# A change to a kernel

A Trainium2 kernel in raw Bass. Each change is traced through the code before it is run; then its result is given, and at the end why.

## The inputs

From the reference program:

~~~python
D_MODEL = 1024
BATCH = 1
SEQ = 256
DEPTH = 1
MIX_WIDTH = D_MODEL
HEAD_DIM = 64
ATTN_WIDTH = MIX_WIDTH // 2
GMLP_WIDTH = MIX_WIDTH - ATTN_WIDTH
N_ATTN_HEADS = ATTN_WIDTH // HEAD_DIM
N_GMLP_HEADS = GMLP_WIDTH // HEAD_DIM
GMLP_HEAD_DIM = GMLP_WIDTH // N_GMLP_HEADS
IN_PROJ_WIDTH = 3 * ATTN_WIDTH + 2 * GMLP_WIDTH
MOBA_BLOCK = 256
MOBA_TOPK = 3
Q_CHUNK = 32
GMLP_CHUNK = 128
D_FF = 2816
ROPE_THETA = 10000.0
NORM_EPS = 1e-6
N_MOD = 9
NEG_INF = -1e30
_first_inputs = first_inputs
_narrow_inputs = first_inputs
DEPTH_2 = 2
GRID_W = 64
CTX_LEN = 256
RMS_EPS = 1e-6
GN_EPS = 1e-6
NA_HEADS = 8
NA_HEAD_DIM = 64
NA_WIDTH = NA_HEADS * NA_HEAD_DIM
WIN_R = 8
WIN_C = 16
HY_WIDTH = D_MODEL - NA_WIDTH
HY_BANDS = 8
HY_EMB = 1 + 2 * HY_BANDS
HY_ORDER = 64
HY_TARGET = 1e-2
HY_FAST_PCT = 0.3
HY_SLOW_PCT = 1.5
EVEN_IN = 3 * NA_WIDTH + 3 * HY_WIDTH
EVEN_CAT = NA_WIDTH + HY_WIDTH
RET_HEADS = 4
RET_KEY_DIM = D_MODEL // RET_HEADS
RET_VAL_DIM = 2 * RET_KEY_DIM
def setup_inputs(seed=0):
    out = dict(first_inputs(seed))
    for name, value in second_inputs(seed + 1).items():
        if name != "x":
            out[name + "_2"] = value
    return out
def setup_inputs(seed=0):
    import zlib
    import numpy as np
    out = dict(_drawn_inputs(seed))
    spreads = {}
    factors = {'gmlp_ln_g': 3.032,
     'gmlp_ln_b': 2.913,
     'ctx_2': 24.954,
     'c_ctx_2': 15.047,
     'b_mod_2': 8.0,
     'norm_gain_2': 8.0,
     'na_q_gain_2': 64.0,
     'na_k_gain_2': 64.0,
     'na_rpb_2': 64.0,
     'hy_conv_b_2': 8.0,
     'hy_fw1_2': 8.0,
     'hy_fb1_2': 8.0,
     'hy_fw2_2': 7.957,
     'hy_fb2_2': 8.0,
     'hy_fw3_2': 7.97,
     'hy_fb3_2': 8.0,
     'hy_fw4_2': 7.992,
     'hy_freq_2': 8.0,
     'ret_logit_f_2': 43.832,
     'ret_logit_b_2': 43.352,
     'ret_in_2': 6.721,
     'ret_out_2': 6.771}
    for name, (base, spread) in spreads.items():
        noise = np.random.default_rng([zlib.crc32(name.encode()), seed]).standard_normal(out[name].shape)
        drawn = base * np.exp(spread * noise) if base else spread * noise
        out[name] = jnp.asarray(drawn.astype(out[name].dtype))
    for name, factor in factors.items():
        out[name] = (out[name] * factor).astype(out[name].dtype)
    return out
~~~

## The kernel

This version passes the check below. Parts that the changes do not touch are left out, as marked.

~~~python
from contextlib import ExitStack
import numpy as np
import concourse.bass as bass
from concourse import mybir
P = 128
D = 1024
SEQ = 256
N_FF = 2816
KD = D // P
KF = N_FF // P
EPS = 1e-6
F32 = mybir.dt.float32
# ... lines 13 to 16 left out
BLK = 2048
DBLK = 11 * P
CREDIT = 2
# ... lines 20 to 31 left out
PHASES = [
# ... lines 33 to 39 left out
    ("l1_in", "m", 24, 512), ("l1_out", "r", 8, 256),
    ("l1_gu2", "t", 22, 256), ("l1_down2", "d", 16, 256),
]
BASE, INFO = {}, {}
_at = 0
for _n, _m, _b, _t in PHASES:
    BASE[_n] = _at
# ... lines 47 to 90 left out
L1_IN = "qqqqkkkkvvvvvvvvgggggggg"
def l1_kept(b):
    return ("g_kept", b - 15) if L1_IN[b] == "g" else ("l1_kept", b + 1)
# ... lines 94 to 108 left out
READS = {"b1_gu1": "b1_0", "b1_in": "b1_1", "b1_out": "merge", "b1_gu2": "b1_2", "l0_gu1": "l0_0", "l0_in": "l0_1",
         "l0_gu2": "l0_2", "l1_gu1": "l1_0", "l1_in": "l1_1", "l1_gu2": "l1_2"}
def two_blocks(nc, x_t, ctx_t, vec, w_t, w_d, w_ada, emb_t, fw1, fw23, fw4, window, dft, rope1, sgu_w, sgu_b,
# ... lines 112 to 125 left out
    raw = sb("raw", [P, 2, BLK])
    whi = sb("whi", [P, 2, BLK], F32R)
    wlo = sb("wlo", [P, 2, BLK], F32R)
# ... lines 129 to 203 left out
    sem = Sems()
    with ExitStack() as ctx:
# ... lines 206 to 222 left out
        def size_of(n):
            for p in ORDER:
                if BASE[p] <= n < BASE[p] + INFO[p][1]:
                    return DBLK if INFO[p][0] == "d" else BLK
            return 0
        @block.sync
        def _(sp):
# ... lines 230 to 237 left out
            def load_b1_in():
                base = BASE["b1_in"]
                first = sum(INFO[p][1] for p in ORDER[:ORDER.index("b1_in")] if INFO[p][0] != "d")
                for b, (kind, x) in enumerate(B1_IN):
                    n = base + b
                    sp.wait_ge(sem["lo_ready"], n - 2 + CREDIT + 1)
# ... lines 244 to 250 left out
            def load_l0_in():
                base = BASE["l0_in"]
                first = sum(INFO[p][1] for p in ORDER[:ORDER.index("l0_in")] if INFO[p][0] != "d")
                for b, (kind, x) in enumerate(L0_IN):
                    n = base + b
                    sp.wait_ge(sem["lo_ready"], n - 2 + CREDIT + 1)
# ... lines 257 to 265 left out
            def load_l1_in():
                base = BASE["l1_in"]
                first = sum(INFO[p][1] for p in ORDER[:ORDER.index("l1_in")] if INFO[p][0] != "d")
                for b in range(len(L1_IN)):
                    n = base + b
                    sp.wait_ge(sem["lo_ready"], n - 2 + CREDIT + 1)
# ... lines 272 to 279 left out
            def load(name):
# ... lines 281 to 286 left out
                if name == "l1_in":
# ... lines 288 to 290 left out
                base = BASE[name]
                size = DBLK if mode == "d" else BLK
                src = w_d if mode == "d" else w_t
                first = sum(INFO[p][1] for p in ORDER[:ORDER.index(name)] if (INFO[p][0] == "d") == (mode == "d"))
                rate = ADA_RATE.get(name, 0)
                def weights(j, u):
                    sp.wait_ge(sem["lo_ready"], j * 2 + (base + u - 2 + CREDIT + 1))
# ... lines 298 to 327 left out
        def _(pool):
            pool.memset(ones[:], 1.0).then_inc(sem["ones_ready"], 1)
            pool.sem_inc(sem["square_used"], CREDIT)
            def sum_squares(name):
                r, base, k = NORMS[name]
                tokens = 256 if name in ("b1_1", "b1_2", "final", "l1_2") else 512
                i = SUMMED_NORMS.index(name)
                pool.wait_ge(sem["square_ready"], base + 1)
                pool.memset(SUM[:, 0:tokens], 0.0).then_inc(sem["sum_zero"], 1)
                pool.wait_ge(sem["sum_zero"], i + 1)
                for c in range(k - 1):
                    pool.wait_ge(sem["square_ready"], base + c + 1)
                    pool.wait_ge(sem["square_used"], base + c + CREDIT)
                    pool.tensor_tensor(SUM[:, 0:tokens], SUM[:, 0:tokens], SQ[:, c % 2, 0:tokens], ALU.add)\
                        .then_inc(sem["square_used"], 1)
            pool.sem_inc(sem["h_lo"], CREDIT)
            def second_lo(name):
                n = BASE[name] + 1
                size = size_of(n)
                pool.wait_ge(sem["hi_ready"], n + 1)
                pool.wait_ge(sem["lo_ready"], n + CREDIT)
                for q in range(4):
                    part = slice(size // 4 * q, size // 4 * (q + 1))
                    ins = pool.tensor_tensor(wlo[:, n % 2, part], raw[:, n % 2, part], whi[:, n % 2, part].bitcast(F32), ALU.subtract)
                ins.then_inc(sem["lo_ready"], 1)
            def hidden_lo(name):
                tokens = INFO[name][2]
                k = FFNS.index(name) * KF
                with pool.Fori(0, KF // 2) as j:
                    for u in range(2):
                        pool.wait_ge(sem["h_hi"], j * 2 + (k + u + 1))
                        pool.tensor_tensor(Hl[:, bass.ds(j * 2 + u, 1), 0:tokens], TMP[:, u:u + 1, 0:tokens],
                                           Hh[:, bass.ds(j * 2 + u, 1), 0:tokens].bitcast(F32), ALU.subtract)\
                            .then_inc(sem["h_lo"], 1)
            pool.wait_ge(sem["filter_done"], 1)
            pool.dma_start(spectrum_dram, HF[:]).then_inc(sem["spectrum_out"], 16)
            pool.wait_ge(sem["spectrum_out"], 16)
            hidden_lo("b1_gu1")
            sum_squares("b1_1")
            second_lo("b1_in")
            def block_lo(n):
                pool.wait_ge(sem["hi_ready"], n + 1)
                for q in range(4):
                    part = slice(512 * q, 512 * q + 512)
                    ins = pool.tensor_tensor(wlo[:, n % 2, part], raw[:, n % 2, part], whi[:, n % 2, part].bitcast(F32), ALU.subtract)
                ins.then_inc(sem["lo_ready"], 1)
            block_lo(BASE["b1_in"] + 2)
            pool.wait_ge(sem["mix1_in"], 96)
            pool.affine_select(out=SW[:, :, :], in_=SW[:, :, :], pattern=[[0, HEADS], [1, P]], compare_op=ALU.is_ge, fill=0.0,
                               base=0, channel_multiplier=-1).then_inc(sem["sgu_w_ready"], 1)
            for n in range(BASE["b1_in"] + 3, BASE["b1_in"] + 12):
                block_lo(n)
            sum_squares("b1_2")
            second_lo("b1_gu2")
            hidden_lo("b1_gu2")
            sum_squares("final")
            second_lo("l0_gu1")
            hidden_lo("l0_gu1")
            sum_squares("l0_1")
            second_lo("l0_in")
            base = BASE["l0_in"]
            def bias_load(h):
                if h >= 2:
                    pool.wait_ge(sem["lat_biased"], h - 1)
                pool.dma_start(NB[:, h % 2, :], na_bias[h]).then_inc(sem[f"na_bias{h % 2}"], 16)
            def bias_scale(h):
                pool.wait_ge(sem[f"na_bias{h % 2}"], 16 * (h // 2 + 1))
                pool.tensor_scalar(NB[:, h % 2, :], NB[:, h % 2, :], 8.0, None, ALU.mult).then_inc(sem["bias_ready"], 1)
            pool.wait_ge(sem["pe_block"], CREDIT + base)
            bias_load(0)
            bias_load(1)
            for i in range(1, HALVES):
                if i % 2:
                    block_lo(base + 2 + i // 2)
                if i == 1:
                    bias_scale(0)
                    bias_scale(1)
                if i >= 6 and (i - 6) // 2 + 2 < HEADS:
                    (bias_scale if i % 2 else bias_load)((i - 6) // 2 + 2)
            for c in range(6):
                src = AO[:, c, :] if c < 4 else U[:, c, :]
                pool.wait_ge(sem["merged_hi"], c + 1)
                pool.tensor_tensor(Yl8[:, c, :], src, Yh8[:, c, :].bitcast(F32), ALU.subtract).then_inc(sem["merged_lo"], 1)
            sum_squares("l0_2")
            second_lo("l0_gu2")
            hidden_lo("l0_gu2")
            sum_squares("l1_0")
            second_lo("l1_gu1")
# ... lines 416 to 422 stand in the diff
                                       pattern=[[1, 256]], compare_op=ALU.is_ge, fill=0.0, base=-128 * kt,
                                       channel_multiplier=-1).then_inc(sem["dec_cut"], 1)
                    pool.wait_ge(sem["dec_exp"], 4 * h + 2 * kt + 2)
# ... lines 426 to 431 stand in the diff
        @block.scalar
        def _(act):
            def ahead(name, per, evac, defer=False):
                base = BASE[name]
                def body(j, last):
                    for u in range(per):
                        if last:
                            n = base + u + 2 + per * j
                            if size_of(n) and not (defer and u == per - 1):
                                hi_static(n, size_of(n))
                            evac(j, u)
                        else:
                            hi_loop(base + u + 2, j * per, size_of(base))
                            evac(j, u)
                repeat(act, name, per, body)
            def first_two(name):
                for n in (BASE[name], BASE[name] + 1):
                    hi_static(n, size_of(n))
            def second(name):
                hi_static(BASE[name] + 1, size_of(BASE[name] + 1))
            def hi_static(n, size):
                act.wait_ge(sem[f"raw{n % 2}_in"], (n // 2 + 1) * 16)
                act.wait_ge(sem["pe_block"], n - 2 + CREDIT + 1)
                act.activation(whi[:, n % 2, 0:size], raw[:, n % 2, 0:size], ACT.Copy).then_inc(sem["hi_ready"], 1)
            def hi_loop(n, step, size):
                act.wait_ge(sem[f"raw{n % 2}_in"], step * 8 + (n // 2 + 1) * 16)
                act.wait_ge(sem["pe_block"], step + (n - 2 + CREDIT + 1))
                act.activation(whi[:, n % 2, 0:size], raw[:, n % 2, 0:size], ACT.Copy).then_inc(sem["hi_ready"], 1)
            def nothing(j, u):
                pass
            def gate_evac(name):
                tokens = INFO[name][2]
                ev = EVAC[name][1]
                def evac(j, u):
                    act.wait_ge(sem["pe_block"], j * 2 + (BASE[name] + u + CREDIT + 1))
                    act.wait_ge(sem["dve_evac"], j * 2 + (ev + u - 1))
                    act.activation(SQ[:, u, 0:tokens], pg[u][:, 0, 0:tokens], ACT.Silu).then_inc(sem["gate_ready"], 1)
                    act.wait_ge(sem["dve_evac"], j * 2 + (ev + u + 1))
                    act.activation(Hh[:, bass.ds(j * 2 + u, 1), 0:tokens], TMP[:, u:u + 1, 0:tokens], ACT.Copy)\
                        .then_inc(sem["h_hi"], 1)
                return evac
            def norm(name, chunks_of, tokens, shift, post, following=None):
                r, base, k = NORMS[name]
                if name not in SUMMED_NORMS:
                    for c in range(k):
                        if name in X_READY:
                            ready, before, per = X_READY[name]
                            act.wait_ge(sem[ready], before + c // per + 1)
                        act.wait_ge(sem["square_used"], base + c - 1 + CREDIT)
                        act.activation(SQ[:, c % 2, 0:tokens], chunks_of(c), ACT.Square).then_inc(sem["square_ready"], 1)
                if name == "b1_0":
                    first_two("b1_gu1")
                if name == "b1_0":
                    act.preload_act_table(ACT.Sqrt)
                act.wait_ge(sem["square_used"], base + k + CREDIT)
                n = tokens // P
                act.activation(small[:, 16:16 + n], norm_bank(name)[:, 0, 0:n], ACT.Sqrt, bias=small[:, 0:1], scale=1.0 / D)\
                    .then_inc(sem["rms_ready"], 1)
                if following:
                    second(following)
                for c in range(k):
                    act.wait_ge(sem["scaled"], base + c + 1)
                    if post == "in_place":
                        continue
                    for s, cols in streams(tokens):
                        ins = act.activation(Yh8[:, c + post, cols], TMP[:, c % 2, cols], ACT.Identity, bias=shift(c, s)) \
                            if shift else act.activation(Yh8[:, c + post, cols], TMP[:, c % 2, cols], ACT.Copy)
                    ins.then_inc(sem["y_hi"], 1)
            def squares(name):
                mode, _, tokens = INFO[name]
                _, base, _ = NORMS[SUMMED[name]]
                done = EVAC[name][1]
                def evac(j, u):
                    if mode == "d" and u % 2 == 0:
                        return
                    if isinstance(j, int) and u == (3 if mode == "d" else 1):
                        act.preload_act_table(ACT.Sqrt)
                    if mode == "t":
                        m = j * 4 + 2 * u
                        act.wait_ge(sem["dve_evac"], j * 2 + (done + u + 1))
# ... lines 512 to 532 left out
            def ffn(blockname, i, tokens):
                which = ("b1", "l0", "l1").index(blockname)
# ... lines 535 to 541 left out
            def b1_next_hi(b):
                n = BASE["b1_in"] + 2 + b
# ... lines 544 to 629 left out
            def next_hi(b):
                n = BASE["l0_in"] + 2 + b
# ... lines 632 to 679 left out
            for i in range(1, HALVES):
# ... lines 681 to 686 left out
                if i in (2, 4, 8, 11):
                    qk_root((2, 4, 8, 11).index(i))
# ... lines 689 to 713 left out
            norm("l1_1", lambda c: X[:, c, 0:512], 512, lambda c, s: mod(2, 3, c, s), 0, "l1_in")
# ... lines 715 to 741 left out
            def keep_g(k):
                n = BASE["l1_in"] + 16 + k
# ... lines 744 to 749 left out
            for b in range(len(L1_IN)):
                hi_static(BASE["l1_in"] + b + 2, BLK)
# ... lines 752 to 759 left out
                if b in (5, 8, 10, 12):
                    decays((5, 8, 10, 12).index(b))
                if b in (10, 12, 14, 17):
                    ret_square((10, 12, 14, 17).index(b))
                    act.preload_act_table(ACT.Sqrt)
                if b in (11, 13, 15, 18):
                    ret_sqrt((11, 13, 15, 18).index(b))
# ... lines 767 to 773 left out
        def _(pe):
# ... lines 775 to 786 left out
            def product(name):
                mode, blocks, tokens = INFO[name]
                base = BASE[name]
                evac, ebase = EVAC[name]
                if mode == "d":
                    h_before = KF * [f.replace("gu", "down") for f in FFNS].index(name) + CREDIT
                    with pe.Fori(0, blocks // 4) as j:
                        for v in range(2):
                            pe.wait_ge(sem[evac], j * 2 + (ebase + v - 2 + 1))
                            for half in range(2):
                                pe.wait_ge(sem["lo_ready"], j * 4 + (base + 2 * v + half + CREDIT + 1))
# ... lines 798 to 806 left out
                with pe.Fori(0, blocks // 2) as j:
                    for u in range(2):
                        pe.wait_ge(sem[evac], j * 2 + (ebase + u - 2 + 1))
                        pe.wait_ge(sem["lo_ready"], j * 2 + (base + u + CREDIT + 1))
# ... lines 811 to 839 left out
            def turn_back(name, tokens):
                pe.wait_ge(sem["rms_inverse"], wide.index(name) + 1)
# ... lines 842 to 882 left out
            b1_base = BASE["b1_in"]
            def b1_half(i):
# ... lines 885 to 888 left out
                if i % 2 == 0:
                    pe.wait_ge(sem["lo_ready"], n + CREDIT + 1)
# ... lines 891 to 899 left out
            def b1_first_halves():
                pe.wait_ge(sem["lo_ready"], b1_base + CREDIT + 1)
# ... lines 902 to 975 left out
            for i in range(2, B1_HALVES):
# ... lines 977 to 984 left out
                if i in (7, 9, 12, 14):
                    turn_rope((7, 9, 12, 14).index(i))
# ... lines 987 to 1015 left out
            base = BASE["l0_in"]
# ... lines 1017 to 1020 left out
            def half_product(i):
# ... lines 1022 to 1024 left out
                if i % 2 == 0:
                    pe.wait_ge(sem["lo_ready"], n + CREDIT + 1)
# ... lines 1027 to 1038 left out
            def first_halves():
                pe.wait_ge(sem["lo_ready"], base + CREDIT + 1)
# ... lines 1041 to 1142 left out
            for i in range(2, HALVES):
# ... lines 1144 to 1147 left out
                if i in (2, 4, 8, 11):
                    qk_sums((2, 4, 8, 11).index(i))
# ... lines 1150 to 1156 left out
                if i in (9, 10, 12, 13):
                    qk_spread((9, 10, 12, 13).index(i) + 4)
# ... lines 1159 to 1206 left out
            def out_block(n, chunks):
                u = n % 2
                for kt in chunks:
                    if n == BASE["l0_out"]:
# ... lines 1211 to 1220 left out
            pe.wait_ge(sem["lo_ready"], BASE["l0_out"] + CREDIT + 1)
            out_block(BASE["l0_out"], range(4))
            long_conv(1, 1, px[0][:, 1, :])
            out_block(BASE["l0_out"], range(4, 8))
            pe.wait_ge(sem["conv_used"], 4)
            for b in range(1, 4):
                if b >= 2:
                    pe.wait_ge(sem["dve_evac"], EVAC["l0_out"][1] + b - 2 + 1)
                pe.wait_ge(sem["lo_ready"], BASE["l0_out"] + b + CREDIT + 1)
                out_block(BASE["l0_out"] + b, range(8))
# ... lines 1231 to 1233 left out
            l1_base = BASE["l1_in"]
            def l1_block(b):
                n, kind = l1_base + b, L1_IN[b]
# ... lines 1237 to 1240 left out
                pe.wait_ge(sem["lo_ready"], n + CREDIT + 1)
# ... lines 1242 to 1293 left out
            for b in range(len(L1_IN)):
# ... lines 1295 to 1300 left out
                if b in (7, 9, 12, 14):
                    ret_scores((7, 9, 12, 14).index(b))
                if b in (10, 12, 14, 17):
                    ret_values((10, 12, 14, 17).index(b))
                if b in (11, 13, 15, 18):
                    ret_variance((11, 13, 15, 18).index(b))
# ... lines 1307 to 1312 left out
            out_base, out_evac = BASE["l1_out"], EVAC["l1_out"][1]
            for u in range(2):
                s, count = l1_kept(22 + u)
                pe.wait_ge(sem[s], count)
                pe.wait_ge(sem["lo_ready"], out_base + u + CREDIT + 1)
# ... lines 1318 to 1324 left out
            with pe.Fori(0, 3) as j:
                for u in range(2):
                    pe.wait_ge(sem["dve_evac"], j * 2 + (out_evac + u + 1))
                    pe.wait_ge(sem["lo_ready"], j * 2 + (out_base + 2 + u + CREDIT + 1))
# ... lines 1329 to 1331 left out
        def _(dve):
# ... lines 1333 to 1340 left out
            dve.sem_inc(sem["lo_ready"], CREDIT)
            dve.sem_inc(sem["ada_used"], CREDIT)
            def lo_static(n, size):
                dve.wait_ge(sem["hi_ready"], n + 1)
                dve.tensor_tensor(wlo[:, n % 2, 0:size], raw[:, n % 2, 0:size], whi[:, n % 2, 0:size].bitcast(F32), ALU.subtract)\
                    .then_inc(sem["lo_ready"], 1)
            def lo_loop(n, step, size):
                dve.wait_ge(sem["hi_ready"], step + (n + 1))
                dve.tensor_tensor(wlo[:, n % 2, 0:size], raw[:, n % 2, 0:size], whi[:, n % 2, 0:size].bitcast(F32), ALU.subtract)\
                    .then_inc(sem["lo_ready"], 1)
# ... lines 1351 to 1394 left out
            def ahead(name, per, evac, defer=False):
                base = BASE[name]
                for k in range(ADA_MORE.get(name, 0)):
                    unit(0, ADA_BASE[name] + k, 2)
                def body(j, last):
                    for u in range(per):
                        units(name, j * per, u)
                        if last:
                            n = base + u + 2 + per * j
                            if size_of(n) and not (defer and u == per - 1):
                                lo_static(n, size_of(n))
# ... lines 1406 to 1410 left out
            def first_two(name):
                for n in (BASE[name], BASE[name] + 1):
                    lo_static(n, size_of(n))
# ... lines 1414 to 1425 left out
            def resid_evac(name, which, n):
                mode, _, tokens = INFO[name]
                base = BASE[name]
# ... lines 1429 to 1448 left out
            def norm(name, chunks_of, tokens, gain, shift, post, following=None):
# ... lines 1450 to 1452 left out
                dve.wait_ge(sem["rms_spread"], wide.index(name) + 1)
# ... lines 1454 to 1478 left out
                if following:
                    dve.wait_ge(sem["lo_ready"], BASE[following] + 2 + CREDIT)
# ... lines 1481 to 1584 left out
            for i in range(1, B1_HALVES):
# ... lines 1586 to 1594 left out
                if i in (7, 9, 12, 14):
                    rope((7, 9, 12, 14).index(i))
# ... lines 1597 to 1612 left out
            dve.wait_ge(sem["rms_spread"], wide.index("merge") + 1)
# ... lines 1614 to 1628 left out
            dve.wait_ge(sem["lo_ready"], BASE["b1_out"] + 2 + CREDIT)
# ... lines 1630 to 1719 left out
            for i in range(2, HALVES):
# ... lines 1721 to 1730 left out
                if i in (2, 4, 8, 11):
                    qk_inverse((2, 4, 8, 11).index(i))
# ... lines 1733 to 1738 left out
                if i in (9, 10, 12, 13):
                    qk_scale((9, 10, 12, 13).index(i) + 4)
# ... lines 1741 to 1770 left out
            dve.wait_ge(sem["lo_ready"], BASE["l0_out"] + 2 + CREDIT)
# ... lines 1772 to 1775 left out
            norm("l1_1", lambda c: X[:, c, 0:512], 512, lambda c, s: mod(2, 4, c, s), lambda c, s: mod(2, 3, c, s), 0, "l1_in")
# ... lines 1777 to 1781 left out
                dve.tensor_scalar(u1, e, 1.0, None, ALU.add).then_inc(sem["decay_dve"], 1)
                dve.wait_ge(sem["decay_act"], 2)
                link(dve.tensor_scalar(u1, u1, -1.0, None, ALU.add))
                link(dve.tensor_scalar(rate, u1, 0.0, None, ALU.is_equal))
                link(dve.tensor_tensor(u1, u1, rate, ALU.add))
                link(dve.reciprocal(u1, u1))
                link(dve.tensor_tensor(ln, ln, e, ALU.mult))
                link(dve.tensor_tensor(ln, ln, u1, ALU.mult))
                link(dve.tensor_tensor(rate, rate, e, ALU.mult))
                link(dve.tensor_tensor(ln, ln, rate, ALU.add))
                dve.scalar_tensor_tensor(rate, lx, 0.0, ln, ALU.min, ALU.subtract).then_inc(sem["decay_dve"], 1)
            def keep_l1(b):
                n, kind = BASE["l1_in"] + b, L1_IN[b]
                src = pg[n % 2]
                dve.wait_ge(sem["pe_block"], n + CREDIT + 1)
                if kind == "q":
                    ins = dve.tensor_copy(Q3[:, 2 * b:2 * b + 2, :], src[:, :, 0:256])
                elif kind == "k":
                    ins = dve.tensor_scalar(K3[:, 2 * (b - 4):2 * (b - 4) + 2, :], src[:, :, :], 1.0 / 16, None, ALU.mult)
                else:
                    at = 256 * (b - 8)
                    ins = dve.tensor_copy(VN3[:, :, at:at + 256], src[:, :, :].rearrange("p a (b n) -> p (a b) n", n=256))
                ins.then_inc(sem["l1_kept"], 1)
            def rope3(k):
                dve.wait_ge(sem["rot3_turned"], k + 1)
                tmp = SQ[:, 0, :].rearrange("p (b n) -> p b n", n=256)
                qk = Q3[:, 2 * k:2 * k + 2, :] if k < 4 else K3[:, 2 * (k - 4):2 * (k - 4) + 2, 0:256]
                dve.tensor_tensor(tmp, px[1][:, k % 2, :].rearrange("p (b n) -> p b n", n=256), ROPE3[:, 2:4, :], ALU.mult)\
                    .then_inc(sem["rot3_read"], 1)
                link(dve.tensor_tensor(qk, qk, ROPE3[:, 0:2, :], ALU.mult))
                dve.wait_ge(sem["rot3_read"], k + 1)
                dve.tensor_tensor(qk, qk, tmp, ALU.add).then_inc(sem["rot3_done"], 1)
                dve.wait_ge(sem["rot3_done"], k + 1)
            def centre_values(h):
                dve.wait_ge(sem["l1_kept"], 10 + 2 * h)
                mean = small[:, 24:28]
                v = VN3[:, :, 512 * h:512 * h + 512]
                link(dve.tensor_reduce(mean, v, AX.X, ALU.add))
                link(dve.tensor_scalar(mean, mean, -1.0 / 512, None, ALU.mult))
                for tt in range(4):
                    ins = dve.tensor_scalar(v[:, tt, :], v[:, tt, :], small[:, 24 + tt:25 + tt], None, ALU.add)
                ins.then_inc(sem["v_centred"], 1)
                dve.wait_ge(sem["v_centred"], h + 1)
            def masked_scores(h):
                dve.wait_ge(sem["dec_cut"], 4 * h + 4)
                if h:
                    dve.wait_ge(sem["ret_masked"], h)
                link(dve.tensor_tensor(DEC[:, 0:2, :], TMP[:, 0, :].rearrange("p (a n) -> p a n", n=256),
                                       TMP[:, 1, :].rearrange("p (a n) -> p a n", n=256), ALU.add))
                dve.wait_ge(sem["dec_ctx"], 4 * h + 4)
                dve.tensor_tensor(DEC[:, 2:4, :], DEC[:, 2:4, :], RS[:, :].rearrange("p (a n) -> p a n", n=256), ALU.add)\
                    .then_inc(sem["dec_summed"], 1)
                dve.wait_ge(sem["dec_summed"], h + 1)
                dve.wait_ge(sem["ret_scores"], h + 1)
                if h >= 2:
                    dve.wait_ge(sem["ret_out"], h - 1)
                dve.tensor_tensor(SM(h), px[0][:, :, :].rearrange("p a (b n) -> p (a b) n", n=256), DEC[:, :, :], ALU.mult)\
                    .then_inc(sem["ret_masked"], 1)
            def square_sum(h):
                dve.wait_ge(sem["ret_sq"], h + 1)
                if h:
                    dve.wait_ge(sem["ret_var"], h)
                link(dve.tensor_tensor(SQ[:, 0, :], SQ[:, 0, :], SQ[:, 1, :], ALU.add))
                dve.tensor_tensor(VS[:, :], SQ[:, 0, 0:256], SQ[:, 0, 256:512], ALU.add).then_inc(sem["ret_summed"], 1)
            def normalise(h):
                dve.wait_ge(sem["ret_root"], h + 1)
                link(dve.reciprocal(RT[:, :], RT[:, :]))
                dve.tensor_tensor(normed(h), px[1][:, :, :].rearrange("p a (b n) -> p (a b) n", n=256),
                                  RT[:, :].unsqueeze(1).broadcast_to([P, 4, 256]), ALU.mult).then_inc(sem["ret_normed"], 1)
            def gate_out(k):
                h, part = k // 2, slice(2 * (k % 2), 2 * (k % 2) + 2)
                dve.wait_ge(sem["g_kept"], k + 1)
                dve.wait_ge(sem["ret_normed"], h + 1)
                g = G3[:, 2 * k:2 * k + 2, :]
                dve.tensor_tensor(g, g, normed(h)[:, part, :], ALU.mult).then_inc(sem["ret_gated"], 1)
            def split_out(k):
                h, part = k // 2, slice(2 * (k % 2), 2 * (k % 2) + 2)
                dve.wait_ge(sem["ret_hi"], k + 1)
                dve.tensor_tensor(OL[:, part, 512 * h + 256:512 * h + 512], G3[:, 2 * k:2 * k + 2, :],
                                  OH[:, 2 * k:2 * k + 2, :].bitcast(F32), ALU.subtract).then_inc(sem["ret_lo"], 1)
# ... lines 1862 to 1868 stand in the diff
                    rope3(b - 1)
                if b in (9, 11, 13, 15):
                    centre_values((9, 11, 13, 15).index(b))
                if b in (7, 9, 12, 14):
                    masked_scores((7, 9, 12, 14).index(b))
                if b in (10, 12, 14, 17):
                    square_sum((10, 12, 14, 17).index(b))
                if b in (11, 13, 15, 18):
                    normalise((11, 13, 15, 18).index(b))
                if b >= 16:
                    gate_out(b - 16)
                if b >= 17:
                    split_out(b - 17)
            split_out(7)
            ahead("l1_out", 2, resid_evac("l1_out", 2, 5), True)
            ffn("l1", 1, 2, 256, 5)
            dve.drain().then_inc(sem["x_final"], 1)
def _t(a):
    return np.ascontiguousarray(a.T.reshape(-1, P, a.shape[0]).transpose(1, 0, 2))
def _tiles(w):
    k, n = w.shape
    return w.reshape(k // P, P, n // 256, 256).transpose(2, 1, 0, 3).reshape(n // 256, P, -1)
def _pairs(w):
    k, n = w.shape
    return w.reshape(k // P, P, 2, n // 256, P).transpose(3, 1, 0, 2, 4).reshape(n // 256, P, -1)
def _deep(w, parts):
    k, n = w.shape
    return w.reshape(parts, k // P // parts, P, n // P, P).transpose(3, 0, 2, 1, 4).reshape(n // P * parts, P, -1)
def _cols(a):
    return np.asarray(a, np.float32).reshape(-1, P).T
def _constants():
    p = np.arange(P)
    ident = np.eye(P, dtype=np.float32)
    rot = {}
    for half in (32, 64):
        r = np.zeros((P, P), np.float32)
        for m in range(P):
            if m % (2 * half) < half:
                r[m + half, m] = -1.0
            else:
                r[m - half, m] = 1.0
        rot[half] = r
    heads = (p[:, None] // 64 == p[None, :] // 64).astype(np.float32)
    consts = np.ascontiguousarray(np.stack([ident, rot[32], heads, rot[64]], 1))
    f32 = np.float32
    inv = np.power(f32(10000.0), -np.arange(32, dtype=f32) / f32(32))
    ang = (np.arange(SEQ, dtype=f32)[None, :] * inv[p % 32][:, None]).astype(np.float64)
    rope1 = np.stack([np.cos(ang), np.sin(ang)], 1).astype(f32)
    inv = np.power(f32(10000.0), -np.arange(64, dtype=f32) / f32(64))
    t = np.arange(SEQ)
    rows = ((t // 64).astype(f32)[None, :] * inv[p % 64][:, None]).astype(np.float64)
    cols = ((t % 64).astype(f32)[None, :] * inv[p % 64][:, None]).astype(np.float64)
    rope2 = np.stack([np.cos(rows), np.cos(cols), np.sin(rows), np.sin(cols)], 1).astype(f32)
    j = np.arange(SEQ)
    ang = 2 * np.pi * (j[None, :] + 0.5) * j[:, None] / 512
    c, s = np.cos(ang), np.sin(ang)
    part = lambda m: m.reshape(2, P, SEQ).transpose(1, 0, 2)
    dft = np.stack([part(c), part(s), part(c.T), part(s.T)], 1).astype(f32)
    a = np.arange(SEQ, dtype=f32)
    tl = np.append(a[:255] * f32(1 / 255), f32(1)).astype(f32)
    w = f32(2 * np.pi) * a / f32(SEQ)
    bw = (np.linspace(1e-4, 7, 8, dtype=f32)[:, None] * w[None, :]).astype(np.float64)
    emb = np.zeros((64, SEQ), f32)
    emb[0], emb[1:9], emb[9:17] = tl, np.cos(bw), -np.sin(bw)
    deltas = np.linspace(np.log(1e-2) / 1.5, np.log(1e-2) / 0.3, 512, dtype=f32)
    win = np.exp(-tl[:, None] * np.abs(deltas)[None, :]).astype(f32).reshape(2, P, 512).transpose(1, 0, 2)
    q = np.arange(SEQ)
    causal = np.where(q[None, :] <= q[:, None], 0.0, NEG).astype(f32).reshape(2, P, SEQ).transpose(1, 0, 2)
    key = (p[:, None, None] + P * np.arange(2)[None, :, None]).astype(f32)
    i = q[None, None, :].astype(f32)
    dist = np.concatenate([np.maximum(i - key, 0), np.maximum(key - i, 0), i + 256 - key, 256 - i + key], 1).astype(f32)
    return {k: np.ascontiguousarray(v) for k, v in dict(
        consts=consts, rope1=rope1, rope2=rope2, dft=dft, emb_t=emb, window=win, causal=causal, dist=dist).items()}
def _na_bias(rpb):
    q = np.arange(SEQ)
    r, c = q // 64, q % 64
    start = np.clip(c - 8, 0, 48)
    inside = (c[None, :] >= start[:, None]) & (c[None, :] < start[:, None] + 16)
    dr = r[None, :] - r[:, None] + 7
    dc = np.where(inside, c[None, :] - c[:, None] + 15, 0)
# ... lines 1949 to 2001 left out
~~~

## The check

Each version is built for the chip and then run in the instruction-level simulator with its race detector on. The run must end, and the outputs must be finite and agree with the reference within bounds. A version can fail by a data race, a semaphore race, a deadlock, NaN or inf, wrong values, a read of memory that it has not written, or a refusal by the build. The simulator fills memory that was never written with NaN and refuses most reads of bytes that still belong to an earlier tile.

## Change 1, to the kernel above

~~~diff
--- before.py
+++ after.py
@@ -416,7 +416,7 @@
             hidden_lo("l1_gu1")
             sum_squares("l1_1")
             second_lo("l1_in")
-            for h in range(4):
+            def decay_cuts(h):
                 for kt in range(2):
                     pool.wait_ge(sem["dec_exp"], 4 * h + 2 * kt + 1)
                     pool.affine_select(out=TMP[:, 0, 256 * kt:256 * kt + 256], in_=TMP[:, 0, 256 * kt:256 * kt + 256],
@@ -426,6 +426,11 @@
                     pool.affine_select(out=TMP[:, 1, 256 * kt:256 * kt + 256], in_=TMP[:, 1, 256 * kt:256 * kt + 256],
                                        pattern=[[-1, 256]], compare_op=ALU.is_ge, fill=0.0, base=128 * kt,
                                        channel_multiplier=1).then_inc(sem["dec_cut"], 1)
+            for b in range(len(L1_IN)):
+                if L1_IN[b + 2:b + 3] in ("k", "v"):
+                    block_lo(BASE["l1_in"] + b + 2)
+                if b in (5, 8, 10, 12):
+                    decay_cuts((5, 8, 10, 12).index(b))
             sum_squares("l1_2")
             second_lo("l1_gu2")
             hidden_lo("l1_gu2")
@@ -1862,7 +1867,8 @@
             for b in range(len(L1_IN)):
                 if b < 16:
                     keep_l1(b)
-                lo_static(BASE["l1_in"] + b + 2, BLK)
+                if L1_IN[b + 2:b + 3] not in ("k", "v"):
+                    lo_static(BASE["l1_in"] + b + 2, BLK)
                 if b == 3:
                     decay_rates()
                 if 1 <= b <= 8:
~~~

### Trace

1. The hunks.
   - Hunk 1: Pool's `for h in range(4)` becomes `decay_cuts(h)`, with the same `TMP`, `dec_exp` and `dec_cut` use.
   - Hunk 2: a Pool loop over 24 values of `b` is added. It calls `block_lo(BASE["l1_in"] + b + 2)` for k and v blocks and the cuts at b = 5, 8, 10, 12. It touches `raw`, `whi`, `wlo`, `hi_ready` and `lo_ready`.
   - Hunk 3: DVE skips `lo_static` for the same blocks.

2. Coverage, with B = BASE["l1_in"]. `L1_IN[4:16]` is k or v, so Pool takes b = 2..13, blocks B+4..B+15. DVE keeps b = 0, 1 (B+2, B+3), b = 14..21 (B+16..B+23) and b = 22, 23. At b = 22 the slice is `""`; the container is a tuple, so `"" in ("k","v")` is False. DVE therefore still splits the first two blocks of the next phase. Each block is split exactly once and the total of increments is unchanged.

3. Operands. `block_lo` runs fp32 subtracts over SBUF slices of 512, four of them covering BLK = 2048. No PSUM is involved, so Pool may run it. Only the last quarter increments. Each Q7 core serves its own partitions, and that increment marks completion of the last instruction; the earlier quarters precede it on the same cores. The helper is defined above its use.

4. Do the cuts deadlock with the splits? Pool at b=5 splits B+7, then waits `dec_exp` up to 4. ACT issues `hi_static(B+7)` before `decays(0)`, the same order. DVE's `masked_scores(0)` at b=7 needs `dec_cut` 4 and block 7, whose split is already behind Pool. At b=12 Pool has split B+14 before `decay_cuts(3)`; the third `masked_scores` at DVE b=12 needs block 12 and `dec_cut` 12, both from earlier Pool work. The body of `decays` is left out, but the printed order shows no cycle.

5. First handoff, DVE block B+3 to Pool block B+4. After the split of B+2, `lo_ready` stands at B+3+CREDIT = B+5. DVE at b=1 runs `keep_l1(1)`, then `lo_static(B+3)`, which waits `hi_ready` B+4. Pool at b=2 runs `block_lo(B+4)`, which waits only `hi_ready` B+5. Does that wait imply that the split of B+3 is done?
   - `hi_static(B+4)` waits `pe_block` at B+4-2+CREDIT+1 = B+5, meaning that PE finished block B+2.
   - PE's block B+2 waits `lo_ready` B+2+CREDIT+1 = B+5, met by the split of B+2.
   - ACT's hi of B+3 precedes its hi of B+4, but that orders ACT only, not DVE's subtraction.
   - The bank reuse of `pg[0]` depends on block 0's keep, which DVE issues before `lo_static(B+3)`.
   Nothing printed makes Pool wait for DVE's split of B+3.

6. Consequence. PE's block B+3 waits `lo_ready` B+3+CREDIT+1 = B+6. DVE's increment for B+3 can meet it, and so can Pool's for B+4. In the second case PE reads `wlo[:, (B+3)%2]` while DVE has not finished writing it. The sync queue's load of B+5 waits the same B+6 and could overwrite `raw` of B+3 still being read. The Trainium skill's overview says that engines run in parallel and synchronise only through semaphores.

7. Is the printed helper guarded elsewhere? `second_lo` has `pool.wait_ge(sem["lo_ready"], n + CREDIT)` before its split, and DVE's `norm` waits `BASE[following] + 2 + CREDIT` after it. Those close the handoffs of blocks B+1 and B+2. `block_lo` has no such wait, and the new loop adds none.

8. Middle trip, b=7: Pool splits B+9 after B+8 on its own queue, so the count is in order there.

9. Second handoff, Pool B+15 to DVE B+16. Pool reaches B+15 only after `decay_cuts(3)`. DVE at b=14 has `keep_l1(14)`, proving block 14 done, then waits `hi_ready` B+17. ACT's hi of B+16 also needs only block 14. So DVE's increment can stand in for B+15's, and PE's wait of B+18 is ambiguous. `masked_scores(3)`, which needs the cuts, follows DVE's split and closes nothing.

10. Lines 752-759 on ACT, 1237-1240 and 1295-1300 on PE are left out; a wait there could order the first handoff, yet none is shown. The later `second_lo("l1_gu2")` has its own wait.

11. Weighing. Coverage, operand legality and progress hold. The fault expected first is two engines incrementing `lo_ready` unordered at B+3 and B+4, with PE's wait for B+6 open to either. The unguarded read of `wlo` follows from that same ambiguity, so a semaphore race is forecast ahead of a data race.

Verdict before the run: it fails with a semaphore race (chance of passing: 8 in 100).

### Result

The version failed with a semaphore race.

~~~text
SemaphoreRace: Pool (I-1505) increments semaphore 118:lo_ready from 226 to 227 and is not ordered after SP (I-828)'s wait for it >= 226, which can be met by DVE (I-12628) (incremented it to 226) and also by this update: on hardware the wait may pass after either.
~~~

## Trying a fix

Steps 5 and 6 found this: with B likely 220, SP's wait for 226 guards the load of B+5, and Pool's 227 is B+4's increment, unordered behind DVE's B+3. Pool needs a wait for 226; step 9's return handoff needs the mirror wait on DVE.

~~~diff
--- before.py
+++ after.py
@@ -428,4 +428,6 @@
                                        channel_multiplier=1).then_inc(sem["dec_cut"], 1)
             for b in range(len(L1_IN)):
+                if b == 2:
+                    pool.wait_ge(sem["lo_ready"], BASE["l1_in"] + 4 + CREDIT)
                 if L1_IN[b + 2:b + 3] in ("k", "v"):
                     block_lo(BASE["l1_in"] + b + 2)
@@ -1868,4 +1870,6 @@
                 if b < 16:
                     keep_l1(b)
+                if b == 14:
+                    dve.wait_ge(sem["lo_ready"], BASE["l1_in"] + 16 + CREDIT)
                 if L1_IN[b + 2:b + 3] not in ("k", "v"):
                     lo_static(BASE["l1_in"] + b + 2, BLK)
~~~

Pool's first increment now follows all B+4+CREDIT earlier ones, and DVE's return follows B+16+CREDIT, so every count names one split. The DVE wait sits before masked_scores(3), but Pool's path to B+15 needs only cuts whose likely dependence is masked_scores(2) at b = 12, so no cycle appears. The remaining risk is a left-out wait that used DVE's split as proof of an earlier keep or rope step; the l1_kept helper makes that less likely. Chance of passing: 77 in 100.

The patched version passed the check.

The run confirms the two waits together in the simulator; neither was tested alone, and the patched version was not run on a chip. They cure the fault, giving up the overlap of the splits at each handoff. A wait inside `block_lo` would also mend the first. "Pool's path to B+15 needs only cuts" is too narrow: `block_lo` also waits for `hi_ready`. The dependence on `masked_scores(2)` and the left-out waits were guesses.

## Why change 1 failed

An increment must be ordered after any wait that it could also meet, or after the increments which that wait counts. The change broke it by letting two engines count on one semaphore with no order between them at the handoff: `hi_ready` shows that ACT's copy is done, not that the other engine's split is.

Before the change DVE made all these increments in sequence. In `b1_in` and `l0_in`, `block_lo` follows Pool's own `second_lo`. On hardware the load could overwrite `raw` while DVE still reads it.

The trace in hindsight. The forecast was right. Step 5 decided it, and step 6 named the SP wait in the message.

Step 9's return handoff reads as a second fault of the same kind. The patched version guards it with a wait for B+16+CREDIT. The message of the failing run does not name it, so that fault is likely but was not shown by a run.

Steps 4 and 10 touched left-out lines. The result settles that no hidden wait ordered the first handoff. The patched version leaves the cuts where the change put them, so its pass settles the deadlock doubt of step 4 in the simulator.

To carry over. When part of a sequence counted on one semaphore moves to another engine, check at each handoff, in both directions, that the new engine's first increment is ordered after the previous engine's last one, or after every wait that it could also meet. A wait for the previous engine's last count gives that order; here the wait on the input's semaphore did not.
